# A change to a kernel

A Trainium2 kernel in raw Bass. Each change is traced through the code before it is run; then its result is given, and at the end why.

## The inputs

From the reference program:

~~~python
D_MODEL = 1024
BATCH = 1
SEQ = 256
DEPTH = 2
DEC_BATCH = 8
DEC_SEQ = 4
PAST_LEN = 1024
PAGE_SIZE = 128
N_HEADS = 8
N_KV = 2
HEAD_DIM = 64
GROUP = N_HEADS // N_KV
CMP_LEN = 32
CMP_STRIDE = 16
SEL_BLOCK = 64
N_SEL = 16
WINDOW = 512
Q_BLOCK = 128
ROPE_THETA = 10000.0
SSM_HEADS = 8
SSM_HEAD_DIM = 64
SSM_INNER = SSM_HEADS * SSM_HEAD_DIM
SSM_GROUPS = 2
SSM_STATE = 64
SSM_CONV = 4
SSM_CONV_DIM = SSM_INNER + 2 * SSM_GROUPS * SSM_STATE
SSM_CHUNK = 128
SC_DIM = 512
SC_WIDTH = 3
N_BRANCH = 3
BRANCH_DIM = 512
D_FF = 2816
N_EXPERTS = 8
TOP_K = 2
D_FF_EXPERT = 3584
N_DENSE = (DEPTH + 1) // 2
N_MOE = DEPTH // 2
EPS = 1e-6
NEG_INF = -1e30
FORCED_SCORE = 1e4
Q_DIM = N_HEADS * HEAD_DIM
KV_DIM = N_KV * HEAD_DIM
SPLITS = (Q_DIM, 6 * KV_DIM, 3 * N_HEADS, SSM_INNER, SSM_CONV_DIM, SSM_HEADS, SC_DIM, SC_DIM, SC_DIM, N_BRANCH * D_MODEL)
IN_DIM = sum(SPLITS)
kernel_name = 'nsa_ssd_shortconv_gated_hybrid_step'
~~~

The reference program's inputs, by name, type and shape:

~~~text
x_prompt: float32 [1, 256, 1024]
x_sample: float32 [8, 4, 1024]
cache_nsa_pages: float32 [2, 80, 128, 4, 2, 64]
cache_nsa_window: float32 [2, 8, 512, 2, 2, 64]
state_ssm: float32 [2, 8, 8, 64, 64]
state_ssm_conv: float32 [2, 8, 3, 768]
state_shortconv: float32 [2, 8, 2, 512]
page_table: int32 [8, 8]
norm_mix: float32 [2, 1024]
w_in: float32 [2, 1024, 7200]
q_norm: float32 [2, 64]
k_norm: float32 [2, 3, 64]
w_cmp: float32 [2, 2, 32, 64, 64]
ssm_conv_w: float32 [2, 4, 768]
ssm_conv_b: float32 [2, 768]
ssm_dt_bias: float32 [2, 8]
ssm_a_log: float32 [2, 8]
ssm_d: float32 [2, 8]
ssm_norm: float32 [2, 512]
sc_conv_w: float32 [2, 3, 512]
w_branch: float32 [2, 3, 512, 1024]
w_out: float32 [2, 1024, 1024]
norm_ffn: float32 [2, 1024]
ffn_w_gate: float32 [1, 1024, 2816]
ffn_w_up: float32 [1, 1024, 2816]
ffn_w_down: float32 [1, 2816, 1024]
moe_router: float32 [1, 1024, 8]
moe_w_gate: float32 [1, 8, 1024, 3584]
moe_w_up: float32 [1, 8, 1024, 3584]
moe_w_down: float32 [1, 8, 3584, 1024]
~~~

## The kernel

This version passes the check below. Parts that the changes do not touch are left out, as marked.

~~~python
import math
from contextlib import ExitStack
import numpy as np
import concourse.bass as bass
from concourse import mybir
D, DEPTH = 1024, 2
TP, NB, TD = 256, 8, 4
TS = NB * TD
T = TP + TS
PAST, PAGE, WIN = 1024, 128, 512
NPG = PAST // PAGE
NH, NKV, HD, GRP = 8, 2, 64, 4
STRIDE, NCS, NCP = 16, 63, 15
SEL, NMID = 64, 14
SSMI, SSMN, XBC, SC = 512, 64, 768, 512
FF, FE, NE = 2816, 3584, 8
EPS, NEG = 1e-6, -1e30
P = 128
KD = D // P
HALF = NB // 2
BPS = 16
RING = 6
MARKS = 32
SLOTF = BPS * P
NQKV, NREST = 10, 22
NCMPB = 64
MIX_BLOCKS = NQKV * KD + 2 * NCMPB + NREST * KD + 3 * KD * KD + 12 * KD + KD * KD
NFD, NFE = FF // P, FE // P
FFN_BLOCKS = NFD * 3 * KD
EXP_BLOCKS = NFE * 3 * KD
PRE_SLOTS = (2 * MIX_BLOCKS + FFN_BLOCKS) // BPS
EXP_SLOTS = EXP_BLOCKS // BPS
N_SLOTS = PRE_SLOTS + NE * EXP_SLOTS
assert (MIX_BLOCKS % BPS, FFN_BLOCKS % BPS, EXP_BLOCKS % BPS, EXP_SLOTS % RING) == (0, 0, 0, 0)
TILES = [(0, 128), (128, 128), (256, 32)]
NCHUNK = 3
def constants():
    c = {}
    eye = np.eye(P, dtype=np.float32)
    i = np.arange(P)
    c["ident"] = eye
    c["ones"] = np.ones((P, P), np.float32)
    c["head_ones"] = (i[:, None] // HD == i[None, :] // HD).astype(np.float32)
    rot = np.zeros((P, P), np.float32)
    for m in range(P):
        if m % HD < HD // 2:
            rot[m + HD // 2, m] = -1.0
        else:
            rot[m - HD // 2, m] = 1.0
    c["rot"] = rot
    row_b, row_g, row_r, row_t = i // 32, i // 16 % 2, i // 4 % 4, i % 4
    grp = row_b * 8 + row_g * 4 + row_t
    c["group_sum"] = (grp[:, None] == grp[None, :]).astype(np.float32)
    half = HD // 2
    inv = np.exp(np.float32(-math.log(10000.0)) * np.arange(half, dtype=np.float32) / np.float32(half)).astype(np.float32)
    pos = np.concatenate([np.arange(TP), PAST + np.tile(np.arange(TD), NB)]).astype(np.float32)
    ang = (pos[None, :] * inv[i % half][:, None]).astype(np.float32)
    c["cos"], c["sin"] = np.cos(ang).astype(np.float32), np.sin(ang).astype(np.float32)
    c["causal0"] = np.where(i[None, :] <= i[:, None], 0, NEG).astype(np.float32)
    c["causal1"] = np.where(np.arange(TP)[None, :] <= i[:, None] + P, 0, NEG).astype(np.float32)
    end = np.arange(NCP) * STRIDE + 31
    qp = i[:, None] + P * np.arange(2)[None, :]
    vis = end[None, None, :] <= qp[:, :, None]
    c["cmp_mask"] = np.where(vis, 0, NEG).astype(np.float32).reshape(P, -1)
    c["cmp_any"] = vis.any(-1).astype(np.float32)
    tb, tt = np.arange(TS) // TD, np.arange(TS) % TD
    new = [np.where((tb[None, :] == (row_b + HALF * h)[:, None]) & (tt[None, :] <= row_t[:, None]), 0, NEG) for h in range(2)]
    c["new_mask"] = np.concatenate(new, 1).astype(np.float32)
    c["win_mask"] = np.where(np.arange(TD)[None, :] > row_t[:, None], 0, NEG).astype(np.float32)
    c["blk_idx"] = np.broadcast_to(np.arange(1, NMID + 1, dtype=np.float32), (P, NMID))
    c["upto0"] = (i[:, None] <= i[None, :]).astype(np.float32)
    c["decay_mask0"] = ((1 - c["upto0"]) * NEG).astype(np.float32)
    same = tb[:, None] == tb[None, :]
    up = np.zeros((P, TS), np.float32)
    up[:TS] = same & (tt[:, None] <= tt[None, :])
    c["upto2"] = up
    c["decay_mask2"] = ((1 - up) * NEG).astype(np.float32)
    sb = np.zeros((P, TS), np.float32)
    sb[:TS] = same
    c["same2"] = sb
    bc = np.zeros((P, NB), np.float32)
    bc[:TS] = tb[:, None] == np.arange(NB)[None, :]
    c["in_batch"] = bc
    c["exp_rank"] = np.broadcast_to(NE - np.arange(NE, dtype=np.float32), (P, NE))
    sel = np.zeros((P, 12, P), np.float32)
    for br in range(3):
        for r in range(GRP):
            for g in range(NKV):
                sel[(g * GRP + r) * 3 + br, br * GRP + r, g * HD:(g + 1) * HD] = 1
    c["gate_sel"] = sel.reshape(P, -1)
    se = np.zeros((P, NE, P), np.float32)
    for e in range(NE):
        se[e, e] = 1
    c["exp_sel"] = se.reshape(P, -1)
    c["eps"] = np.full((P, 1), EPS, np.float32)
    return c
CONST = constants()
# ... lines 98 to 101 left out
N_CONST = _n
PAR = {"norm_mix": KD, "norm_ffn": KD, "qk_norm": 7, "conv_w": 4 * 6, "conv_b": 6, "ssm_d": 4, "ssm_norm": 4,
# ... lines 104 to 108 left out
N_PAR = _n
XBCW = 3 + TP + NB * (3 + TD)
SCW = 2 + TP + NB * (2 + TD)
def build(nc, xT_in, consts, params, wstream, page_table, kc_pages, vc_pages, slc_pages, win_kT, win_v, win_rows,
          ssm_in, conv_in, sc_in, y_out, kv_out, win_out, ssm_p_out, ssm_s_out, conv_out, sc_out):
    f32, i32 = mybir.dt.float32, mybir.dt.int32
    ALU, ACT, AX = mybir.AluOpType, mybir.ActivationFunctionType, mybir.AxisListType
    V, A = nc.vector, nc.scalar
    with ExitStack() as ctx:
        def sb(name, cols, dt=f32):
            return ctx.enter_context(nc.sbuf_tensor(name, [P, cols], dt))
        def sem(name):
            return ctx.enter_context(nc.semaphore(name))
        xT_ = sb("xT", KD * T)
        xn_ = sb("xn", KD * T)
# ... lines 124 to 127 left out
        wring = sb("wring", RING * SLOTF)
# ... lines 129 to 133 left out
        REG = 12100
        reg = sb("phase_region", REG)
        ptab = sb("ptab", NB * NPG, i32)
        def view(t, off, *dims):
            n = int(np.prod(dims))
            ap = t[:, off:off + n]
            if len(dims) == 2:
                ap = ap.rearrange("p (a b) -> p a b", b=dims[1])
            elif len(dims) == 3:
                ap = ap.rearrange("p (a b c) -> p a b c", b=dims[1], c=dims[2])
            elif len(dims) == 4:
                ap = ap.rearrange("p (a b c d) -> p a b c d", b=dims[1], c=dims[2], d=dims[3])
            return ap
        xT, xn, tmp = (view(t, 0, KD, T) for t in (xT_, xn_, tmp_))
        oN, oS, oC = (view(t, 0, 4, T) for t in (oN_, oS_, oC_))
        class Region:
            def __init__(self, at):
                self.at = at
            def __call__(self, *dims):
                ap = view(reg, self.at, *dims)
                self.at += int(np.prod(dims))
                assert self.at <= REG, self.at
                return ap
# ... lines 157 to 211 left out
        rf = Region(0)
        h = rf(NFE, T)
        cb = rf(NE, T)
        gs_ = rf(6, T)
        rl, rl2, rs1, rs2, rt = (view(reg, k * 24, 3, NE) for k in range(5))
        rm1, rm2, re, rg1, rg2 = (view(reg, 120 + k * 3, 3, 1) for k in range(5))
        combT = view(reg, 200, T)
        def C(name, rows=P):
            a, n = CONST_AT[name]
            return cst[0:rows, a:a + n]
        def PR(l, name, i=0, n=1):
            a, _ = PAR_AT[name]
            a += l * N_PAR + i
            return par[:, a:a + n]
        def bc(ap, axis, n):
            a = ap.unsqueeze(axis)
            shape = list(a.shape)
            shape[axis] = n
            return a.to_broadcast(shape)
        psum = [ctx.enter_context(nc.psum_tensor(f"bank{i}", [P, 512], f32)) for i in range(8)]
        bank_full = [sem(f"bank_full{i}") for i in range(8)]
        bank_free = [sem(f"bank_free{i}") for i in range(8)]
        w_full = [sem(f"w_full{i}") for i in range(RING)]
        w_free = [sem(f"w_free{i}") for i in range(RING)]
        pg_full = [sem(f"pg_full{i}") for i in range(3)]
        names = ("const_in x_in ptab_in table_read sq_ready std_ready xn_ready x_ready small_ready gates_ready qkv_ready "
                 "qksq_ready rq_ready qk_normed qk_ready vtok_ready kc_ready vcT_ready vc_ready smax exp_ready pt_ready otok_ready "
                 "qbd_ready scmax sc_exp pc_ready ptc_ready ssmax ss_exp pts_ready orow_ready gT_ready gB_ready attn_done "
                 "xbc_ready z_ready st_in xbcc_raw xbcc_ready scc_ready cols_ready spa sp_exp ea_ready dD_ready eb_ready seg_ready "
                 "dec_exp dec_ready tl_sub tl_ready cp_ready xdt_ready btok_ready h_ready bm_ready y_ready ysq_ready ystd_ready "
                 "oS_ready mix_done gate_sig merged_ready silu_ready h_up comb_ready combT_ready cb_ready "
                 "rl_ready re_sub re_exp kv_done hp_done hs_done cc_done win_done dve_chain act_chain pool_zero "
                 "y_done oC_ready scb_ready sc_conv hs_in").split()
        S = {n: sem(n) for n in names}
        use_of = {}
        moe_base = [0]
        MOE_USES = 2 * NFE + KD
        assert MOE_USES % 8 == 0
        def full(eng, key, it=None):
            u = use_of[key]
            n = u // 8 + 1
            eng.wait_ge(bank_full[u % 8], n if it is None else n + it * (MOE_USES // 8))
            return psum[u % 8]
        def free(key):
            return bank_free[use_of[key] % 8]
        def ready(eng, name, n):
            eng.wait_ge(S[name], n)
        FILLS = [(l, hf, what) for l in range(DEPTH) for hf in range(2) for what in ("kc", "vc", "slc0", "slc1", "win")]
        fill_dmas = {"kc": HALF * NPG, "vc": HALF * NPG, "slc0": 2 * NPG, "slc1": 2 * NPG, "win": 1 + HALF}
# ... lines 261 to 264 left out
        def page_slot(f):
            return 4096 * fill_at[f][0]
        UNITS = [(g, qt, br) for g in range(NKV) for qt in range(2) for br in range(3)]
        block = ctx.enter_context(nc.Block())
        @block.tensor
        def _(pe):
            uses = [0]
            blk = [0]
            last_slot = [-1]
            def bank(key):
                u = uses[0]
                uses[0] += 1
                use_of[key] = u
                if u >= 8:
                    pe.wait_ge(bank_free[u % 8], u // 8)
                return psum[u % 8], bank_full[u % 8]
            def wblock():
                n = blk[0]
                blk[0] += 1
                s, o = divmod(n, BPS)
                release = None
                if s != last_slot[0]:
                    pe.wait_ge(w_full[s % RING], 16 * (s // RING + 1))
                    if s > 0:
                        release = w_free[(s - 1) % RING]
                    last_slot[0] = s
                a = (s % RING) * SLOTF + o * P
                return wring[:, a:a + P], release
            def product(key, n, rhs, width=T, w=wblock):
                ps, done = bank(key)
                for k in range(n):
                    wb, release = w()
                    mm = nc.tensor.matmul(ps[:, 0:width], wb, rhs(k), start=(k == 0), stop=(k == n - 1))
                    if release is not None:
                        mm.then_inc(release, 1)
                mm.then_inc(done, 1)
            def column_sum(key, n, lhs, rhs):
                ps, done = bank(key)
                for k in range(n):
                    mm = nc.tensor.matmul(ps[:, 0:T], lhs, rhs(k), start=(k == 0), stop=(k == n - 1))
                mm.then_inc(done, 1)
            ident = C("ident")
            pe.wait_ge(S["const_in"], 32)
            for l in range(DEPTH):
# ... lines 309 to 330 left out
                nc.tensor.transpose(ps[0:24, 0:TS], gates[0:TS, 2, :], C("ident", TS)[:, 0:TS]).then_inc(done, 1)
# ... lines 332 to 518 left out
                        nc.tensor.matmul(ps[:, 0:w], C("ones", n), decay[0:n, part * 512:part * 512 + w],
                                         start=True, stop=True).then_inc(done, 1)
# ... lines 521 to 575 left out
                if l == 0:
                    for f in range(NFD):
                        product(("fg", f), KD, lambda k: xn[:, k, :])
                        product(("fu", f), KD, lambda k: xn[:, k, :])
                    pe.wait_ge(free(("fu", NFD - 1)), use_of[("fu", NFD - 1)] // 8 + 1)
                    for m in range(KD):
                        product(("fd", m), NFD, lambda k: h[:, k, :])
# ... lines 583 to 588 left out
            ready(pe, "comb_ready", 1)
            ps, done = bank(("combT",))
            for tt, (t0, n) in enumerate(TILES):
                mm = nc.tensor.transpose(ps[0:NE, t0:t0 + n], rt[0:n, tt, :], C("ident", n)[:, 0:n])
            mm.then_inc(done, 1)
            ready(pe, "combT_ready", 1)
            for e in range(NE):
                ps, done = bank(("cb", e))
                nc.tensor.matmul(ps[:, 0:T], C("exp_sel", NE)[:, e * P:(e + 1) * P], combT[0:NE, :],
                                 start=True, stop=True).then_inc(done, 1)
            base = uses[0]
            assert blk[0] == PRE_SLOTS * BPS
            with pe.Fori(0, NE) as e:
                def ebank(key, i):
                    u = base + i
                    use_of[key] = u
                    pe.wait_ge(bank_free[u % 8], e * (MOE_USES // 8) + u // 8)
                    return psum[u % 8], bank_full[u % 8]
                n = [0]
                def eproduct(key, i, nk, rhs):
                    ps, done = ebank(key, i)
                    for k in range(nk):
                        s, o = divmod(n[0], BPS)
                        n[0] += 1
                        s += PRE_SLOTS
                        if o == 0:
                            pe.wait_ge(w_full[s % RING], e * (16 * EXP_SLOTS // RING) + 16 * (s // RING + 1))
                        a = (s % RING) * SLOTF + o * P
                        mm = nc.tensor.matmul(ps[:, 0:T], wring[:, a:a + P], rhs(k), start=(k == 0), stop=(k == nk - 1))
                        if o == 0:
                            mm.then_inc(w_free[(s - 1) % RING], 1)
                    mm.then_inc(done, 1)
                for f in range(NFE):
                    eproduct(("eg", f), 2 * f, KD, lambda k: xn[:, k, :])
                    eproduct(("eu", f), 2 * f + 1, KD, lambda k: xn[:, k, :])
                u = use_of[("eu", NFE - 1)]
                pe.wait_ge(bank_free[u % 8], e * (MOE_USES // 8) + u // 8 + 1)
                for m in range(KD):
                    eproduct(("ed", m), 2 * NFE + m, NFE, lambda k: h[:, k, :])
        @block.sync
        def _(sp):
            sp.dma_start(cst[:, :], consts).then_inc(S["const_in"], 16)
            sp.dma_start(par[:, :], params).then_inc(S["const_in"], 16)
            sp.dma_start(xT_[:, :], xT_in).then_inc(S["x_in"], 16)
            def load(pos, index):
                sp.dma_start(wring[:, pos * SLOTF:(pos + 1) * SLOTF],
                             wstream[index, :, :].rearrange("a p n -> (a p) n")).then_inc(w_full[pos], 16)
            for s in range(RING):
                load(s, bass.ds(s, 1))
            rounds = (N_SLOTS - RING) // RING
            with sp.Fori(0, rounds) as i:
                for s in range(RING):
                    sp.wait_ge(w_free[s], i + 1)
                    load(s, bass.ds(i * RING + (RING + s), 1))
            for s in range(RING * (rounds + 1), N_SLOTS):
                sp.wait_ge(w_free[s % RING], s // RING)
                load(s % RING, bass.ds(s, 1))
            ready(sp, "x_ready", 4)
            sp.dma_start(y_out, xT_[:, :]).then_inc(S["y_done"], 16)
            sp.wait_ge(S["y_done"], 16)
        @block.gpsimd
        def _(pool):
            pool.dma_start(ptab[0:1, :], page_table).then_inc(S["ptab_in"], 16)
            ready(pool, "ptab_in", 16)
            n_pool = kc_pages.shape[0] // DEPTH
            def fill(f):
# ... lines 655 to 663 left out
                if what == "win":
                    pool.dma_start(view(pages, at, HALF, WIN),
                                   win_kT[l, :, hf * HALF:(hf + 1) * HALF, :]).then_inc(pg_full[pos], 16)
                    for bi in range(HALF):
                        pool.dma_start(view(pages, at + 2048 + bi * 512, 4, P),
                                       win_v[l, hf * HALF + bi]).then_inc(pg_full[pos], 16)
                    return
                src, width, b0, nb = {"kc": (kc_pages, P, 0, HALF), "vc": (vc_pages, P, 0, HALF),
# ... lines 672 to 713 left out
        def _(act):
            chain, marks = [0], [0]
            def link(ins):
                chain[0] += 1
                ins.then_inc(S["act_chain"], 1)
                act.wait_ge(S["act_chain"], chain[0])
            def copy(out, in_):
                return A.activation(out, in_, ACT.Copy)
            def evac(key, out, cols, rows=P, name=None):
                ps = full(act, key)
                src = ps[0:rows, 0:cols]
                if len(out.shape) == 3:
                    src = src.rearrange("p (a b) -> p a b", b=out.shape[2])
                copy(out, src).then_inc(free(key), 1)
            def signal(name):
                marks[0] += 1
                k = marks[0] % MARKS
                A.activation(mark[0:1, k:k + 1], eps[0:1, :], ACT.Copy).then_inc(S[name], 1)
# ... lines 732 to 735 left out
            def rms(l, which):
                A.activation(tmp_[:, :], xT_[:, :], ACT.Square).then_inc(S["sq_ready"], 1)
                ps = full(act, ("ss", l, which))
                A.activation(std[:, :], ps[:, 0:T], ACT.Sqrt, bias=eps, scale=1.0 / D).then_inc(free(("ss", l, which)), 1)
            for l in range(DEPTH):
# ... lines 741 to 842 left out
                ready(act, "y_ready", l + 1)
                A.activation(tmp[:, 0:4, :], oS, ACT.Square).then_inc(S["ysq_ready"], 1)
                ps = full(act, ("yss", l))
                A.activation(std[:, :], ps[:, 0:T], ACT.Sqrt, bias=eps, scale=1.0 / SSMI).then_inc(free(("yss", l)), 1)
# ... lines 847 to 849 left out
                for m in range(KD):
                    for k3 in range(3):
                        ps = full(act, ("gate", l, m, k3))
                        if m >= 2 and k3 == 0:
                            ready(act, "gate_sig", l * KD + m - 1)
                        A.activation(gs_[:, (m % 2) * 3 + k3, :], ps[:, 0:T], ACT.Sigmoid).then_inc(free(("gate", l, m, k3)), 1)
                ready(act, "x_ready", 2 * l + 1)
                rms(l, 1)
                if l == 0:
                    for f in range(NFD):
                        ps = full(act, ("fg", f))
                        if f >= 2:
                            act.wait_ge(free(("fu", f - 2)), use_of[("fu", f - 2)] // 8 + 1)
                        A.activation(gs_[:, f % 2, :], ps[:, 0:T], ACT.Silu).then_inc(free(("fg", f)), 1)
            ready(act, "re_sub", 1)
            A.activation(re, re, ACT.Exp).then_inc(S["re_exp"], 1)
            evac(("combT",), combT[0:NE, :], T, NE)
            signal("combT_ready")
            for e in range(NE):
                evac(("cb", e), cb[:, e, :], T)
            signal("cb_ready")
            with act.Fori(0, NE) as e:
                for f in range(NFE):
                    ps = full(act, ("eg", f), e)
                    u = use_of[("eu", f - 2 if f >= 2 else NFE - 2 + f)]
                    back = 0 if f >= 2 else MOE_USES // 8
                    act.wait_ge(bank_free[u % 8], e * (MOE_USES // 8) + (u // 8 + 1 - back))
                    A.activation(gs_[:, f % 2, :], ps[:, 0:T], ACT.Silu).then_inc(free(("eg", f)), 1)
        @block.vector
        def _(dve):
            chain, marks = [0], [0]
            def link(ins):
                chain[0] += 1
                ins.then_inc(S["dve_chain"], 1)
                dve.wait_ge(S["dve_chain"], chain[0])
            def signal(name):
                marks[0] += 1
                k = MARKS + marks[0] % MARKS
                V.memset(mark[0:1, k:k + 1], 0.0).then_inc(S[name], 1)
            def after(key):
                dve.wait_ge(free(key), use_of[key] // 8 + 1)
            dve.wait_ge(S["const_in"], 32)
            dve.wait_ge(S["x_in"], 16)
            V.memset(std[:, :], 0.0)
            V.memset(reg[:, :], 0.0).then_inc(S["pool_zero"], 1)
            def rms(l, which, w):
                dve.wait_ge(free(("ss", l, which)), use_of[("ss", l, which)] // 8 + 1)
                link(V.reciprocal(std[:, :], std[:, :]))
                for k in range(KD):
                    last = V.scalar_tensor_tensor(xn[:, k, :], xT[:, k, :], PR(l, w, k), std[:, :], ALU.mult, ALU.mult)
                last.then_inc(S["xn_ready"], 1)
                dve.wait_ge(S["xn_ready"], 2 * l + which + 1)
            for l in range(DEPTH):
# ... lines 903 to 931 left out
                    V.tensor_reduce(mx[:, n % 2, :], s, AX.X, ALU.max, negate=True).then_inc(S["smax"], 1)
# ... lines 933 to 966 left out
                    V.tensor_reduce(smx[:, 0:1], S_c[:, 0:NCS], AX.X, ALU.max, negate=True).then_inc(S["scmax"], 1)
                    ready(dve, "sc_exp", it + 1)
                    link(V.reciprocal(srs[:, 0:1], ssm[:, 0:1]))
                    V.tensor_scalar(S_c[:, 0:NCS], S_c[:, 0:NCS], srs[:, 0:1], None, ALU.mult).then_inc(S["pc_ready"], 1)
# ... lines 971 to 996 left out
                        V.tensor_reduce(smx[:, br:br + 1], S_s[:, 0:ncol + TS], AX.X, ALU.max, negate=True).then_inc(S["ssmax"], 1)
# ... lines 998 to 1027 left out
                V.tensor_copy(sp_v, tmp_[:, 0:24].rearrange("p (a b) -> p a b", a=3)).then_inc(S["attn_done"], 1)
                dve.wait_ge(S["attn_done"], l + 1)
                link(V.tensor_scalar(sp_e, sp_v, -1.0, None, ALU.mult))
                V.tensor_tensor(sp_e, sp_e, sp_v, ALU.max).then_inc(S["spa"], 1)
# ... lines 1032 to 1085 left out
                V.tensor_tensor(oC, oC, scc, ALU.mult).then_inc(S["oC_ready"], 1)
# ... lines 1087 to 1096 left out
                    V.tensor_tensor(d3, bc(up, 1, NH), bc(dta[0:n, c, :], 2, n), ALU.mult).then_inc(S["dD_ready"], 1)
# ... lines 1098 to 1100 left out
                    V.tensor_tensor(tail[0:n, :], acs[0:n, NH:], acs[0:n, 0:NH], ALU.subtract).then_inc(S["tl_sub"], 1)
# ... lines 1102 to 1107 left out
                    V.tensor_tensor(d3, d3, bc(mk, 1, NH), ALU.add).then_inc(S["seg_ready"], 1)
# ... lines 1109 to 1171 left out
                V.tensor_tensor(oS, oS, zs, ALU.mult).then_inc(S["y_ready"], 1)
# ... lines 1173 to 1194 left out
                for m in range(KD):
                    ps = full(dve, ("o", l, m))
                    V.tensor_tensor(xT[:, m, :], xT[:, m, :], ps[:, 0:T], ALU.add).then_inc(free(("o", l, m)), 1)
                signal("x_ready")
                rms(l, 1, "norm_ffn")
                if l == 0:
                    for f in range(NFD):
                        g_u = use_of[("fg", f)]
                        dve.wait_ge(bank_free[g_u % 8], g_u // 8 + 1)
                        ps = full(dve, ("fu", f))
                        V.tensor_tensor(h[:, f, :], gs_[:, f % 2, :], ps[:, 0:T], ALU.mult).then_inc(free(("fu", f)), 1)
                    for m in range(KD):
                        ps = full(dve, ("fd", m))
                        V.tensor_tensor(xT[:, m, :], xT[:, m, :], ps[:, 0:T], ALU.add).then_inc(free(("fd", m)), 1)
                    signal("x_ready")
                    after(("fd", 7))
            link(V.memset(rl, 0.0))
            ps = full(dve, ("router",))
            V.tensor_copy(rl[0:TS, 2, :], ps[0:TS, 16:24])
            V.tensor_copy(rl[:, 0:2, :], ps[:, 0:16].rearrange("p (a b) -> p a b", a=2)).then_inc(free(("router",)), 1)
            after(("router",))
            rank = bc(C("exp_rank"), 1, 3)
            def best(src, sel, m):
                link(V.tensor_reduce(m, src, AX.X, ALU.max))
                link(V.tensor_tensor(sel, src, m.to_broadcast([P, 3, NE]), ALU.is_equal))
                link(V.tensor_tensor(sel, sel, rank, ALU.mult))
                link(V.tensor_reduce(rg1, sel, AX.X, ALU.max))
                link(V.tensor_tensor(sel, rank, rg1.to_broadcast([P, 3, NE]), ALU.is_equal))
# ... lines 1223 to 1225 left out
            V.tensor_tensor(re, rm2, rm1, ALU.subtract).then_inc(S["re_sub"], 1)
# ... lines 1227 to 1232 left out
            V.tensor_tensor(rt, rt, rs2, ALU.add).then_inc(S["comb_ready"], 1)
            ready(dve, "cb_ready", 1)
            with dve.Fori(0, NE) as e:
                for f in range(NFE):
                    g_u = use_of[("eg", f)]
                    dve.wait_ge(bank_free[g_u % 8], e * (MOE_USES // 8) + g_u // 8 + 1)
                    ps = full(dve, ("eu", f), e)
                    V.tensor_tensor(h[:, f, :], gs_[:, f % 2, :], ps[:, 0:T], ALU.mult).then_inc(free(("eu", f)), 1)
                for m in range(KD):
                    ps = full(dve, ("ed", m), e)
                    V.tensor_tensor(gs_[:, 2 + m % 2, :], ps[:, 0:T], cb[:, bass.ds(e, 1), :].rearrange("p a t -> p (a t)"), ALU.mult)\
                        .then_inc(free(("ed", m)), 1)
                    u = use_of[("ed", m)]
                    dve.wait_ge(bank_free[u % 8], e * (MOE_USES // 8) + u // 8 + 1)
                    last = V.tensor_tensor(xT[:, m, :], xT[:, m, :], gs_[:, 2 + m % 2, :], ALU.add)
            signal("x_ready")
def blocks(w):
    K, N = w.shape
    return w.reshape(K // P, P, N // P, P).transpose(2, 0, 1, 3)
def head_tiles(cols):
    return cols.reshape(NKV, GRP, HD).transpose(1, 0, 2).reshape(-1)
def weight_stream(a):
    out = np.empty((N_SLOTS * BPS, P, P), np.float32)
    at = 0
    def put(b):
        nonlocal at
        b = b.reshape(-1, P, P)
        out[at:at + len(b)] = b
        at += len(b)
# ... lines 1262 to 1293 left out
def feature_cols(v, n):
    return v.reshape(-1, P).T.reshape(P, -1)
def layer_params(a):
    out = np.zeros((P, DEPTH, N_PAR), np.float32)
    def put(l, name, v):
        at, n = PAR_AT[name]
        out[:, l, at:at + n] = v.reshape(P, n)
    for l in range(DEPTH):
        put(l, "norm_mix", feature_cols(a["norm_mix"][l], KD))
        put(l, "norm_ffn", feature_cols(a["norm_ffn"][l], KD))
        qk = np.concatenate([np.tile(a["q_norm"][l], (4, 2)), np.tile(a["k_norm"][l], (1, 2))])
# ... lines 1305 to 1310 left out
        put(l, "dt_bias", np.tile(a["ssm_dt_bias"][l], (P, 1)))
        put(l, "a_log", np.tile(a["ssm_a_log"][l], (P, 1)))
# ... lines 1313 to 1318 left out
def kernel(**inputs):
# ... lines 1320 to 1324 left out
    def ext(name, arr):
        arr = np.ascontiguousarray(arr)
        arrays["in_" + name] = arr
        args.append(nc.dram_tensor("in_" + name, arr.shape, mybir.dt.from_np(arr.dtype), kind="ExternalInput").ap())
    def out(name, shape):
        args.append(nc.dram_tensor("out_" + name, shape, mybir.dt.float32, kind="ExternalOutput").ap())
# ... lines 1331 to 1362 left out
    rows = kv[:, :, 0:2].reshape(DEPTH, T, 4, NKV, HD)
# ... lines 1364 to 1377 left out
    return tuple(np.ascontiguousarray(v) for v in (
        y[:TP].reshape(1, TP, D), y[TP:].reshape(NB, TD, D), nsa_p, nsa_s, win_p, win_s, ssm_p, ssm_s,
        conv_p, conv_s, sc_p, sc_s))
~~~

## The check

Each version is built for the chip and then run in the instruction-level simulator with its race detector on. The run must end, and the outputs must be finite and agree with the reference within bounds. A version can fail by a data race, a semaphore race, a deadlock, NaN or inf, wrong values, a read of memory that it has not written, or a refusal by the build. The simulator fills memory that was never written with NaN and refuses most reads of bytes that still belong to an earlier tile.

## Change 1, to the kernel above

~~~diff
--- before.py
+++ after.py
@@ -21,6 +21,8 @@
 BPS = 16
 RING = 6
 MARKS = 32
+CAP = 96
+MAX_PASSES = NE + 2 * (TP + NB * TD) // (CAP + 1)
 SLOTF = BPS * P
 NQKV, NREST = 10, 22
 NCMPB = 64
@@ -81,6 +83,8 @@
     bc = np.zeros((P, NB), np.float32)
     bc[:TS] = tb[:, None] == np.arange(NB)[None, :]
     c["in_batch"] = bc
+    c["iota"] = np.broadcast_to(np.arange(T, dtype=np.float32), (P, T))
+    c["before"] = (i[:, None] < i[None, :]).astype(np.float32)
     c["exp_rank"] = np.broadcast_to(NE - np.arange(NE, dtype=np.float32), (P, NE))
     sel = np.zeros((P, 12, P), np.float32)
     for br in range(3):
@@ -88,10 +92,6 @@
             for g in range(NKV):
                 sel[(g * GRP + r) * 3 + br, br * GRP + r, g * HD:(g + 1) * HD] = 1
     c["gate_sel"] = sel.reshape(P, -1)
-    se = np.zeros((P, NE, P), np.float32)
-    for e in range(NE):
-        se[e, e] = 1
-    c["exp_sel"] = se.reshape(P, -1)
     c["eps"] = np.full((P, 1), EPS, np.float32)
     return c
 CONST = constants()
@@ -134,6 +134,7 @@
         REG = 12100
         reg = sb("phase_region", REG)
         ptab = sb("ptab", NB * NPG, i32)
+        passes = sb("passes", 3 * 16, i32)
         def view(t, off, *dims):
             n = int(np.prod(dims))
             ap = t[:, off:off + n]
@@ -210,12 +211,21 @@
         hs = rd(NB, GRP, HD)
         bm = rd(NB, P)
         rf = Region(0)
-        h = rf(NFE, T)
-        cb = rf(NE, T)
+        h = rf(NFD, T)
         gs_ = rf(6, T)
-        rl, rl2, rs1, rs2, rt = (view(reg, k * 24, 3, NE) for k in range(5))
-        rm1, rm2, re, rg1, rg2 = (view(reg, 120 + k * 3, 3, 1) for k in range(5))
-        combT = view(reg, 200, T)
+        rm = Region(0)
+        xtok = rm(3, D)
+        he = rm(NFE, CAP)
+        xe = rm(KD, CAP)
+        pick, pickw = rm(3, CAP), rm(3, CAP)
+        spread = rm(T)
+        yT, yS = rm(KD, CAP), rm(KD, P)
+        sg = rm(2, 2 * CAP)
+        rl, rl2, rs1, rs2, rt, rank, mask = (rm(3, NE) for k in range(7))
+        rm1, rm2, re, rg1, rg2 = (rm(3, 1) for k in range(5))
+        cnt, runs, en1, en2, en3 = (rm(NE) for k in range(5))
+        le, lei = rm(16, NE), rm(16, NE)
+        tabf = rm(3 * 16)
         def C(name, rows=P):
             a, n = CONST_AT[name]
             return cst[0:rows, a:a + n]
@@ -234,28 +244,33 @@
         w_full = [sem(f"w_full{i}") for i in range(RING)]
         w_free = [sem(f"w_free{i}") for i in range(RING)]
         pg_full = [sem(f"pg_full{i}") for i in range(3)]
-        names = ("const_in x_in ptab_in table_read sq_ready std_ready xn_ready x_ready small_ready gates_ready qkv_ready "
-                 "qksq_ready rq_ready qk_normed qk_ready vtok_ready kc_ready vcT_ready vc_ready smax exp_ready pt_ready otok_ready "
-                 "qbd_ready scmax sc_exp pc_ready ptc_ready ssmax ss_exp pts_ready orow_ready gT_ready gB_ready attn_done "
-                 "xbc_ready z_ready st_in xbcc_raw xbcc_ready scc_ready cols_ready spa sp_exp ea_ready dD_ready eb_ready seg_ready "
-                 "dec_exp dec_ready tl_sub tl_ready cp_ready xdt_ready btok_ready h_ready bm_ready y_ready ysq_ready ystd_ready "
-                 "oS_ready mix_done gate_sig merged_ready silu_ready h_up comb_ready combT_ready cb_ready "
-                 "rl_ready re_sub re_exp kv_done hp_done hs_done cc_done win_done dve_chain act_chain pool_zero "
-                 "y_done oC_ready scb_ready sc_conv hs_in").split()
+        names = ("const_in x_in ptab_in sq_ready xn_ready x_ready small_ready gates_ready qkv_ready qksq_ready "
+                 "rq_ready qk_normed qk_ready vtok_ready vcT_ready vc_ready smax exp_ready pt_ready otok_ready "
+                 "qbd_ready scmax sc_exp pc_ready ptc_ready ssmax ss_exp pts_ready orow_ready gT_ready attn_done "
+                 "xbc_ready st_in xbcc_raw xbcc_ready scc_ready cols_ready spa sp_exp ea_ready dD_ready eb_ready "
+                 "seg_ready dec_exp dec_ready tl_sub tl_ready cp_ready xdt_ready btok_ready h_ready bm_ready "
+                 "y_ready ysq_ready oS_ready mix_done gate_sig merged_ready silu_ready cnt_ready pick_ready "
+                 "table_ready zero_ready re_sub re_exp kv_done hp_done hs_done cc_done win_done dve_chain "
+                 "act_chain pool_zero y_done oC_ready scb_ready sc_conv hs_in").split()
         S = {n: sem(n) for n in names}
         use_of = {}
         moe_base = [0]
-        MOE_USES = 2 * NFE + KD
+        MOE_USES = 32
         assert MOE_USES % 8 == 0
         def full(eng, key, it=None):
             u = use_of[key]
             n = u // 8 + 1
             eng.wait_ge(bank_full[u % 8], n if it is None else n + it * (MOE_USES // 8))
             return psum[u % 8]
+        def freed(eng, key, it=None, back=0):
+            u = use_of[key]
+            n = u // 8 + 1 - back * (MOE_USES // 8)
+            eng.wait_ge(bank_free[u % 8], n if it is None else it * (MOE_USES // 8) + n)
         def free(key):
             return bank_free[use_of[key] % 8]
         def ready(eng, name, n):
             eng.wait_ge(S[name], n)
+        DOWN = ((0, 3), (3, 3), (6, 2))
         FILLS = [(l, hf, what) for l in range(DEPTH) for hf in range(2) for what in ("kc", "vc", "slc0", "slc1", "win")]
         fill_dmas = {"kc": HALF * NPG, "vc": HALF * NPG, "slc0": 2 * NPG, "slc1": 2 * NPG, "win": 1 + HALF}
         fill_at, fill_sum = {}, [0, 0, 0]
@@ -586,45 +601,113 @@
                     mm = nc.tensor.matmul(ps[0:n, NE * tt:NE * tt + NE], xn[:, k, t0:t0 + n],
                                           PR(1, "router", NE * k, NE), start=(k == 0), stop=(k == KD - 1))
             mm.then_inc(done, 1)
-            ready(pe, "comb_ready", 1)
-            ps, done = bank(("combT",))
             for tt, (t0, n) in enumerate(TILES):
-                mm = nc.tensor.transpose(ps[0:NE, t0:t0 + n], rt[0:n, tt, :], C("ident", n)[:, 0:n])
+                for hf in range(2):
+                    ps, done = bank(("xtk", tt, hf))
+                    for k in range(4):
+                        mm = nc.tensor.transpose(ps[0:n, k * P:(k + 1) * P], xn[:, 4 * hf + k, t0:t0 + n], ident)
+                    mm.then_inc(done, 1)
+            ready(pe, "cnt_ready", 1)
+            ps, done = bank(("cnt",))
+            for tt, (t0, n) in enumerate(TILES):
+                nc.tensor.matmul(ps[:, 0:NE], C("ones", n), mask[0:n, tt, :], start=(tt == 0), stop=(tt == 2))
+            for tt, (t0, n) in enumerate(TILES):
+                o = ps[0:n, NE * (tt + 1):NE * (tt + 2)]
+                for t2 in range(tt):
+                    nc.tensor.matmul(o, C("ones")[:, 0:n], mask[:, t2, :], start=(t2 == 0), stop=False)
+                mm = nc.tensor.matmul(o, C("before", n)[:, 0:n], mask[0:n, tt, :], start=(tt == 0), stop=True)
             mm.then_inc(done, 1)
-            ready(pe, "combT_ready", 1)
-            for e in range(NE):
-                ps, done = bank(("cb", e))
-                nc.tensor.matmul(ps[:, 0:T], C("exp_sel", NE)[:, e * P:(e + 1) * P], combT[0:NE, :],
-                                 start=True, stop=True).then_inc(done, 1)
+            at = [0]
+            inloop = [None]
+            def pbank(key):
+                u = base + at[0]
+                at[0] += 1
+                use_of[key] = u
+                pe.wait_ge(bank_free[u % 8], inloop[0] * (MOE_USES // 8) + u // 8)
+                return psum[u % 8], bank_full[u % 8]
+            def gather(bank_, key):
+                for hf in range(2):
+                    ps, done = bank_((key, hf))
+                    for k in range(4):
+                        for tt, (t0, n) in enumerate(TILES):
+                            c0 = (4 * hf + k) * P
+                            mm = nc.tensor.matmul(ps[:, k * CAP:(k + 1) * CAP], xtok[0:n, tt, c0:c0 + P], pick[0:n, tt, :],
+                                                  start=(tt == 0), stop=(tt == 2))
+                    mm.then_inc(done, 1)
+            def to_slots(key):
+                for hf in range(2):
+                    ps, done = pbank((key, hf))
+                    for k in range(4):
+                        mm = nc.tensor.transpose(ps[0:CAP, k * P:(k + 1) * P], yT[:, 4 * hf + k, :], ident)
+                    mm.then_inc(done, 1)
+            def scatter(key):
+                for m in range(KD):
+                    ps, done = pbank((key, m))
+                    nc.tensor.matmul(ps[:, 0:T], yS[0:CAP, m, :], spread[0:CAP, :], start=True, stop=True).then_inc(done, 1)
+            ready(pe, "pick_ready", 1)
+            gather(bank, "xe0")
+            ready(pe, "table_ready", 1)
+            n_pass = pe.value_load(passes[0:1, 32:33], min_val=NE, max_val=MAX_PASSES)
+            freed(pe, ("xe0", 1))
             base = uses[0]
             assert blk[0] == PRE_SLOTS * BPS
-            with pe.Fori(0, NE) as e:
-                def ebank(key, i):
-                    u = base + i
-                    use_of[key] = u
-                    pe.wait_ge(bank_free[u % 8], e * (MOE_USES // 8) + u // 8)
-                    return psum[u % 8], bank_full[u % 8]
-                n = [0]
-                def eproduct(key, i, nk, rhs):
-                    ps, done = ebank(key, i)
-                    for k in range(nk):
-                        s, o = divmod(n[0], BPS)
-                        n[0] += 1
-                        s += PRE_SLOTS
-                        if o == 0:
-                            pe.wait_ge(w_full[s % RING], e * (16 * EXP_SLOTS // RING) + 16 * (s // RING + 1))
-                        a = (s % RING) * SLOTF + o * P
-                        mm = nc.tensor.matmul(ps[:, 0:T], wring[:, a:a + P], rhs(k), start=(k == 0), stop=(k == nk - 1))
-                        if o == 0:
-                            mm.then_inc(w_free[(s - 1) % RING], 1)
+            with pe.Fori(0, n_pass) as i:
+                inloop[0] = i
+                nb = [0]
+                def wmul(out, rhs, start, stop):
+                    s, o = divmod(nb[0], BPS)
+                    nb[0] += 1
+                    s += PRE_SLOTS
+                    if o == 0:
+                        pe.wait_ge(w_full[s % RING], i * (16 * EXP_SLOTS // RING) + 16 * (s // RING + 1))
+                    a = (s % RING) * SLOTF + o * P
+                    mm = nc.tensor.matmul(out, wring[:, a:a + P], rhs, start=start, stop=stop)
+                    if o == 0:
+                        mm.then_inc(w_free[(s - 1) % RING], 1)
+                    return mm
+                def gate_up(q):
+                    ps, done = pbank(("gu", q))
+                    for f in range(2):
+                        for part in range(2):
+                            c0 = (2 * part + f) * CAP
+                            for k in range(KD):
+                                mm = wmul(ps[:, c0:c0 + CAP], xe[:, k, :], k == 0, k == KD - 1)
                     mm.then_inc(done, 1)
-                for f in range(NFE):
-                    eproduct(("eg", f), 2 * f, KD, lambda k: xn[:, k, :])
-                    eproduct(("eu", f), 2 * f + 1, KD, lambda k: xn[:, k, :])
-                u = use_of[("eu", NFE - 1)]
-                pe.wait_ge(bank_free[u % 8], e * (MOE_USES // 8) + u // 8 + 1)
-                for m in range(KD):
-                    eproduct(("ed", m), 2 * NFE + m, NFE, lambda k: h[:, k, :])
+                use_of[("dn", 2)] = base + MOE_USES - 1
+                use_of[("xe", 1)] = base + MOE_USES - 4
+                use_of[("sp", 2)] = base + 16
+                freed(pe, ("xe", 1), i, 1)
+                gate_up(0)
+                gate_up(1)
+                freed(pe, ("dn", 2), i, 1)
+                to_slots("yt")
+                gate_up(2)
+                gate_up(3)
+                freed(pe, ("yt", 1), i)
+                freed(pe, ("sp", 2), i, 1)
+                scatter("sc")
+                for tt, (t0, n) in enumerate(TILES):
+                    ps, done = pbank(("sp", tt))
+                    nc.tensor.transpose(ps[0:CAP, 0:P], pickw[:, tt, :], ident).then_inc(done, 1)
+                for q in range(4, NFE // 2):
+                    gate_up(q)
+                pe.wait_ge(S["pick_ready"], i + 2)
+                gather(pbank, "xe")
+                freed(pe, ("gu", NFE // 2 - 1), i)
+                for d, (m0, nm) in enumerate(DOWN):
+                    ps, done = pbank(("dn", d))
+                    for m in range(nm):
+                        for k in range(NFE):
+                            mm = wmul(ps[:, m * CAP:(m + 1) * CAP], he[:, k, :], k == 0, k == NFE - 1)
+                    mm.then_inc(done, 1)
+                assert at[0] == MOE_USES and nb[0] == EXP_BLOCKS
+                assert (use_of[("dn", 2)], use_of[("xe", 1)], use_of[("sp", 2)]) == (base + 31, base + 28, base + 16)
+            inloop[0] = n_pass - 1
+            freed(pe, ("dn", 2), n_pass - 1)
+            to_slots("yt_last")
+            freed(pe, ("yt_last", 1), n_pass - 1)
+            freed(pe, ("sp", 2), n_pass - 1)
+            scatter("sc_last")
         @block.sync
         def _(sp):
             sp.dma_start(cst[:, :], consts).then_inc(S["const_in"], 16)
@@ -635,14 +718,29 @@
                              wstream[index, :, :].rearrange("a p n -> (a p) n")).then_inc(w_full[pos], 16)
             for s in range(RING):
                 load(s, bass.ds(s, 1))
-            rounds = (N_SLOTS - RING) // RING
+            known = PRE_SLOTS + RING
+            rounds = (known - RING) // RING
             with sp.Fori(0, rounds) as i:
                 for s in range(RING):
                     sp.wait_ge(w_free[s], i + 1)
                     load(s, bass.ds(i * RING + (RING + s), 1))
-            for s in range(RING * (rounds + 1), N_SLOTS):
+            for s in range(RING * (rounds + 1), known):
                 sp.wait_ge(w_free[s % RING], s // RING)
                 load(s % RING, bass.ds(s, 1))
+            ready(sp, "table_ready", 1)
+            n_pass = sp.value_load(passes[0:1, 32:33], min_val=NE, max_val=MAX_PASSES)
+            def pass_slots(i, ex, first, last):
+                for s in range(first, last):
+                    pos = (PRE_SLOTS + s) % RING
+                    sp.wait_ge(w_free[pos], i * (EXP_SLOTS // RING) + (PRE_SLOTS + s) // RING)
+                    load(pos, bass.ds(ex * EXP_SLOTS + (PRE_SLOTS + s), 1))
+            with sp.Fori(0, n_pass - 1) as i:
+                ex = sp.value_load(passes[0:1, bass.ds(i, 1)], min_val=0, max_val=NE - 1)
+                pass_slots(i, ex, RING, EXP_SLOTS)
+                ex2 = sp.value_load(passes[0:1, bass.ds(i + 1, 1)], min_val=0, max_val=NE - 1)
+                pass_slots(i + 1, ex2, 0, RING)
+            ex = sp.value_load(passes[0:1, bass.ds(n_pass - 1, 1)], min_val=0, max_val=NE - 1)
+            pass_slots(n_pass - 1, ex, RING, EXP_SLOTS)
             ready(sp, "x_ready", 4)
             sp.dma_start(y_out, xT_[:, :]).then_inc(S["y_done"], 16)
             sp.wait_ge(S["y_done"], 16)
@@ -863,18 +961,43 @@
                         A.activation(gs_[:, f % 2, :], ps[:, 0:T], ACT.Silu).then_inc(free(("fg", f)), 1)
             ready(act, "re_sub", 1)
             A.activation(re, re, ACT.Exp).then_inc(S["re_exp"], 1)
-            evac(("combT",), combT[0:NE, :], T, NE)
-            signal("combT_ready")
-            for e in range(NE):
-                evac(("cb", e), cb[:, e, :], T)
-            signal("cb_ready")
-            with act.Fori(0, NE) as e:
-                for f in range(NFE):
-                    ps = full(act, ("eg", f), e)
-                    u = use_of[("eu", f - 2 if f >= 2 else NFE - 2 + f)]
-                    back = 0 if f >= 2 else MOE_USES // 8
-                    act.wait_ge(bank_free[u % 8], e * (MOE_USES // 8) + (u // 8 + 1 - back))
-                    A.activation(gs_[:, f % 2, :], ps[:, 0:T], ACT.Silu).then_inc(free(("eg", f)), 1)
+            for tt, (t0, n) in enumerate(TILES):
+                for hf in range(2):
+                    evac(("xtk", tt, hf), xtok[0:n, tt, 512 * hf:512 * hf + 512], 512, n)
+            def take(key, out, rows, cols, it):
+                ps = full(act, key, it)
+                src = ps[0:rows, 0:cols]
+                if len(out.shape) == 3:
+                    src = src.rearrange("p (a b) -> p a b", b=out.shape[2])
+                copy(out, src).then_inc(free(key), 1)
+            def take_slots(key, it):
+                for hf in range(2):
+                    take((key, hf), yS[0:CAP, 4 * hf:4 * hf + 4, :], CAP, 512, it)
+            def take_gather(key, it):
+                for hf in range(2):
+                    take((key, hf), xe[:, 4 * hf:4 * hf + 4, :], P, 4 * CAP, it)
+            ready(act, "zero_ready", 1)
+            take_gather("xe0", None)
+            ready(act, "table_ready", 1)
+            n_pass = act.value_load(passes[0:1, 32:33], min_val=NE, max_val=MAX_PASSES)
+            with act.Fori(0, n_pass) as i:
+                def silu(q):
+                    ps = full(act, ("gu", q), i)
+                    freed(act, ("gu", q - 2 if q >= 2 else NFE // 2 - 2 + q), i, 0 if q >= 2 else 1)
+                    A.activation(sg[:, q % 2, :], ps[:, 0:2 * CAP], ACT.Silu).then_inc(S["silu_ready"], 1)
+                silu(0)
+                silu(1)
+                take_slots("yt", i)
+                silu(2)
+                silu(3)
+                for tt, (t0, n) in enumerate(TILES):
+                    take(("sp", tt), spread[0:CAP, t0:t0 + n], CAP, n, i)
+                for q in range(4, NFE // 2):
+                    silu(q)
+                take_gather("xe", i)
+                for d, (m0, nm) in enumerate(DOWN):
+                    take(("dn", d), yT[:, m0:m0 + nm, :], P, nm * CAP, i)
+            take_slots("yt_last", n_pass - 1)
         @block.vector
         def _(dve):
             chain, marks = [0], [0]
@@ -1213,16 +1336,17 @@
             V.tensor_copy(rl[0:TS, 2, :], ps[0:TS, 16:24])
             V.tensor_copy(rl[:, 0:2, :], ps[:, 0:16].rearrange("p (a b) -> p a b", a=2)).then_inc(free(("router",)), 1)
             after(("router",))
-            rank = bc(C("exp_rank"), 1, 3)
+            prefer = bc(C("exp_rank"), 1, 3)
             def best(src, sel, m):
                 link(V.tensor_reduce(m, src, AX.X, ALU.max))
                 link(V.tensor_tensor(sel, src, m.to_broadcast([P, 3, NE]), ALU.is_equal))
-                link(V.tensor_tensor(sel, sel, rank, ALU.mult))
+                link(V.tensor_tensor(sel, sel, prefer, ALU.mult))
                 link(V.tensor_reduce(rg1, sel, AX.X, ALU.max))
-                link(V.tensor_tensor(sel, rank, rg1.to_broadcast([P, 3, NE]), ALU.is_equal))
+                link(V.tensor_tensor(sel, prefer, rg1.to_broadcast([P, 3, NE]), ALU.is_equal))
             best(rl, rs1, rm1)
             link(V.scalar_tensor_tensor(rl2, rs1, NEG, rl, ALU.mult, ALU.add))
             best(rl2, rs2, rm2)
+            V.tensor_tensor(mask, rs1, rs2, ALU.add).then_inc(S["cnt_ready"], 1)
             V.tensor_tensor(re, rm2, rm1, ALU.subtract).then_inc(S["re_sub"], 1)
             ready(dve, "re_exp", 1)
             link(V.tensor_scalar(rg1, re, 1.0, None, ALU.add))
@@ -1230,21 +1354,67 @@
             link(V.tensor_tensor(rg2, re, rg1, ALU.mult))
             link(V.tensor_tensor(rt, rs1, rg1.to_broadcast([P, 3, NE]), ALU.mult))
             link(V.tensor_tensor(rs2, rs2, rg2.to_broadcast([P, 3, NE]), ALU.mult))
-            V.tensor_tensor(rt, rt, rs2, ALU.add).then_inc(S["comb_ready"], 1)
-            ready(dve, "cb_ready", 1)
-            with dve.Fori(0, NE) as e:
-                for f in range(NFE):
-                    g_u = use_of[("eg", f)]
-                    dve.wait_ge(bank_free[g_u % 8], e * (MOE_USES // 8) + g_u // 8 + 1)
-                    ps = full(dve, ("eu", f), e)
-                    V.tensor_tensor(h[:, f, :], gs_[:, f % 2, :], ps[:, 0:T], ALU.mult).then_inc(free(("eu", f)), 1)
+            link(V.tensor_tensor(rt, rt, rs2, ALU.add))
+            ps = full(dve, ("cnt",))
+            link(V.tensor_copy(cnt, ps[:, 0:NE]))
+            V.tensor_copy(rank[0:TS, 2, :], ps[0:TS, 3 * NE:4 * NE])
+            V.tensor_copy(rank[:, 0:2, :], ps[:, NE:3 * NE].rearrange("p (a b) -> p a b", a=2)).then_inc(free(("cnt",)), 1)
+            freed(dve, ("cnt",))
+            link(V.scalar_tensor_tensor(rank, rank, 1000.0, mask, ALU.add, ALU.mult))
+            link(V.tensor_scalar(rank, rank, -1000.0, None, ALU.add))
+            link(V.tensor_scalar(runs, cnt, float(CAP), 1.0, ALU.is_gt, ALU.add))
+            link(V.tensor_scalar(en1, cnt, 2.0 * CAP, None, ALU.is_gt))
+            link(V.tensor_tensor(runs, runs, en1, ALU.add))
+            src = runs
+            for step, dst in ((1, en1), (2, en2), (4, en3)):
+                V.tensor_copy(dst[:, 0:step], src[:, 0:step])
+                link(V.tensor_tensor(dst[:, step:NE], src[:, step:NE], src[:, 0:NE - step], ALU.add))
+                src = dst
+            link(V.tensor_tensor(le, bc(en3, 1, 16), bc(C("iota")[:, 0:16], 2, NE), ALU.is_le))
+            link(V.tensor_reduce(tabf[:, 0:16], le, AX.X, ALU.add))
+            link(V.tensor_scalar(tabf[:, 0:16], tabf[:, 0:16], NE - 1.0, None, ALU.min))
+            link(V.tensor_tensor(lei, le, bc(runs, 1, 16), ALU.mult))
+            link(V.tensor_reduce(tabf[:, 16:32], lei, AX.X, ALU.add))
+            link(V.tensor_tensor(tabf[:, 16:32], C("iota")[:, 0:16], tabf[:, 16:32], ALU.subtract))
+            link(V.tensor_scalar(tabf[:, 16:32], tabf[:, 16:32], float(CAP), 2.0 * CAP, ALU.mult, ALU.min))
+            V.tensor_copy(tabf[:, 32:33], en3[:, NE - 1:NE])
+            link(V.memset(tabf[:, 33:48], 0.0))
+            V.tensor_copy(passes[0:1, :], tabf[0:1, :]).then_inc(S["table_ready"], 1)
+            ready(dve, "table_ready", 1)
+            def make_pick(i):
+                ex = dve.value_load(passes[0:1, bass.ds(i, 1)], min_val=0, max_val=NE - 1)
+                slot = dve.value_load(passes[0:1, bass.ds(i + 16, 1)], min_val=0, max_val=2 * CAP)
+                for tt, (t0, n) in enumerate(TILES):
+                    mine = rank[0:n, tt, bass.ds(ex, 1)]
+                    slots = C("iota", n)[:, bass.ds(slot, CAP)]
+                    V.tensor_scalar(pickw[0:n, tt, :], slots, mine, rt[0:n, tt, bass.ds(ex, 1)], ALU.is_equal, ALU.mult)
+                    last = V.tensor_scalar(pick[0:n, tt, :], slots, mine, None, ALU.is_equal)
+                last.then_inc(S["pick_ready"], 1)
+            V.memset(yT, 0.0)
+            link(V.memset(pickw, 0.0))
+            V.memset(spread, 0.0).then_inc(S["zero_ready"], 1)
+            make_pick(0)
+            n_pass = dve.value_load(passes[0:1, 32:33], min_val=NE, max_val=MAX_PASSES)
+            def add_scatter(key, it):
                 for m in range(KD):
-                    ps = full(dve, ("ed", m), e)
-                    V.tensor_tensor(gs_[:, 2 + m % 2, :], ps[:, 0:T], cb[:, bass.ds(e, 1), :].rearrange("p a t -> p (a t)"), ALU.mult)\
-                        .then_inc(free(("ed", m)), 1)
-                    u = use_of[("ed", m)]
-                    dve.wait_ge(bank_free[u % 8], e * (MOE_USES // 8) + u // 8 + 1)
-                    last = V.tensor_tensor(xT[:, m, :], xT[:, m, :], gs_[:, 2 + m % 2, :], ALU.add)
+                    ps = full(dve, (key, m), it)
+                    last = V.tensor_tensor(xT[:, m, :], xT[:, m, :], ps[:, 0:T], ALU.add)
+                    last.then_inc(free((key, m)), 1)
+            with dve.Fori(0, n_pass) as i:
+                def up(q):
+                    dve.wait_ge(S["silu_ready"], i * (NFE // 2) + q + 1)
+                    ps = full(dve, ("gu", q), i)
+                    V.tensor_tensor(he[:, 2 * q:2 * q + 2, :], sg[:, q % 2, :].rearrange("p (a b) -> p a b", a=2),
+                                    ps[:, 2 * CAP:4 * CAP].rearrange("p (a b) -> p a b", a=2), ALU.mult)\
+                        .then_inc(free(("gu", q)), 1)
+                for q in range(4):
+                    up(q)
+                add_scatter("sc", i)
+                full(dve, ("sp", 2), i)
+                make_pick(i + 1)
+                for q in range(4, NFE // 2):
+                    up(q)
+            add_scatter("sc_last", n_pass - 1)
             signal("x_ready")
 def blocks(w):
     K, N = w.shape
~~~

### Trace

1. The diff, hunk by hunk.
- Constants: `CAP = 96`, `MAX_PASSES`; `iota` and `before` added, `exp_sel` removed.
- SBUF: `passes`, 48 int32 columns.
- Region: `h` shrinks to `rf(NFD, T)`, so `gs_` moves; new region `rm` holds `xtok`, `he`, `xe`, `pick`, `pickw`, `spread`, `yT`, `yS`, `sg` and the router scratch.
- Semaphores: `comb_ready`, `combT_ready`, `cb_ready` and others go; `cnt_ready`, `pick_ready`, `table_ready`, `zero_ready` come. `MOE_USES = 32`; helper `freed`.
- PE: token-major transposes `xtk`, counts `cnt`, gather `xe0`, then a loop of `n_pass` passes and a tail.
- SP: weights loaded up to `known`, then by the table.
- ACT: evacuations of `xtk`, `xe0`, the pass loop, the tail.
- DVE: `mask`, ranks, the pass table, `make_pick`, pass loop, tail.

2. Space in `rm`, in columns: `xtok` 3072, `he` 2688 (5760), `xe` 768 (6528), two picks 576 (7104), `spread` 288 (7392), `yT` 768 (8160), `yS` 1024 (9184), `sg` 384 (9568), seven of 24 (9736), five of 3 (9751), five of 8 (9791), two of 128 (10047), `tabf` 48 (10095). This is below `REG` 12100. The constants shrink by 1024-288-128 columns, more than `passes` adds.

3. `gs_` moves from 10368..12096 to 6336..8064, and the mix phase also writes it. Does a state still being stored lie there? The views and output DMAs are in omitted lines, so this stays undecided and carries no weight.

4. Pass table. Every expert has `runs` of 1 plus one above 96 and one above 192. With 576 picks at most 576//97 = 5 extra passes occur, so `n_pass` is 8 to 13. The prefix sums with steps 1, 2, 4 give inclusive sums in `en3`; counting `en3 <= i` gives the expert, capped at 7. Slot is (i-start)*96 capped at 192, and 192+96 = 288 fits `iota`. Entry `i + 1 + 16` is at most 29 of 48. `rank` becomes -1000 where `mask` is 0. Each dependent small step is linked. The arithmetic closes.

5. Weight ring. `PRE_SLOTS` = (2*736+528)/16 = 125 and `EXP_SLOTS` = 42. SP knows slots up to 130, the first six of expert 0, and pass 0 is always expert 0. Slot 130 waits `w_free[4] >= 21`; slots 4, 10, ..., 124 give 21 releases, the last by PE's first `wmul` on slot 125. Slot 125 is loaded by round 19 of the loop, so there is no cycle. In `pass_slots`, s=6, i=0 has position 5 and waits 131//6 = 21: slots 5 to 125, 21 releases. Pass i adds 7 per position, matching 42/6. The largest index is 7*42+125+41 = 460 of 461.

6. Banks within a pass: gu0-1 at 0-1, `yt` 2-3, gu2-3 at 4-5, `sc` 6-13, `sp` 14-16, gu4-13 at 17-26, `xe` 27-28, `dn` 29-31. That is 32, and the predeclared 16, 28 and 31 agree. Each use has one free: DVE for `gu` and `sc`, ACT for the others. Four frees per bank per pass match `MOE_USES // 8`. The tail at base+32 with `n_pass - 1` continues the count.

7. Can the pass deadlock? `sc` at index 8 needs bank 0, freed by `up(0)`; index 10 needs `yt`, freed by ACT after `silu(1)`; `sp` at 14 needs `sc` 0 added. DVE then waits for `sp` 2, makes pick i+1, and `gather` waits `pick_ready` i+2. Every producer is earlier in its queue. Closed.

8. Buffers inside the loop. `sg`: ACT waits for gu q-2 freed, DVE waits `silu_ready` at i*14+q+1; this also keeps ACT and DVE from reading one PSUM bank at once. `pick`: DVE waits for `sp` 2, behind the earlier gather in PE order; the Trainium skill's TensorE page says MATMULs start and complete in program order. `he`: `up(0)` of pass i+1 waits for gu0, issued after all `dn` of pass i. `yT`, `yS`, `spread` follow the same pattern, and their zeros precede `pick_ready` on DVE.

9. PSUM accumulation. `gate_up`, `gather`, `dn` and `cnt` put several column groups in one bank, but each group ends before the next `start`. The skill's PSUM page says `first_mm` clears bits over the bank and leaves data, so finished columns survive. Closed.

10. Prologue, buffer `xtok`. Writers: ACT, `evac(("xtk", tt, hf), xtok[0:n, tt, 512 * hf:512 * hf + 512], 512, n)`, six instructions, each incrementing only its `bank_free`. Reader: PE, `gather(bank, "xe0")`, matmul on `xtok[0:n, tt, c0:c0 + P]`. What makes PE wait for ACT? The printed wait is `ready(pe, "pick_ready", 1)`, incremented by DVE at the end of `make_pick(0)`.

11. Does `pick_ready` imply the evacuations transitively? DVE's only wait on ACT here is `ready(dve, "re_exp", 1)`. On ACT, `re_exp` is incremented by the Exp placed before the `xtk` evacuations, so it covers none of them. DVE later waits for the `cnt` bank (PE), its own chain, `freed(dve, ("cnt",))` (its own increment) and `table_ready` (its own). `zero_ready` goes the other way, DVE to ACT. No path there.

12. Do the bank waits supply the order? Let router be use R. Then `xtk` is R+1..R+6, `cnt` R+7, `xe0` R+8 and R+9. `bank()` waits for the use eight earlier: R+8 waits for router, freed by DVE; R+9 waits for `xtk` (0,0) only. The first gather, hf=0, reads `xtok` columns 0..511 of all three tiles with no evacuation awaited. The second reads 512..1023, while only columns 0..511 of tile 0 are covered.

13. Does a later wait arrive in time? `freed(pe, ("xe", 1), i, 1)` at i=0 is use base-4 = R+6, `xtk` (2,1), which would cover all six, but it stands inside the loop after the gather. `freed(pe, ("xe0", 1))` also follows the gather. The removed `combT_ready` and `cb_ready` have no counterpart for `xtok`. In time, DVE's chain of several dozen small operations may well outlast the six copies, so the values could come out right, but nothing orders the accesses.

14. Remaining places. `xe` is ordered by `freed(pe, ("xe0", 1))`. `mask` is ordered by `cnt_ready`. `passes` is read after `table_ready` by PE, SP, ACT and DVE. The dynamic scalar operands in `make_pick` share fp32; the Trainium skill does not say that a register offset there is refused.

15. Forecast: the unordered write of `xtok` by ACT and read by PE in the `xe0` gather is present on every schedule and should be reported by the race detector before the passes begin. The moved `gs_` is only a possible second fault. The expected failure is a data race on SBUF.

Verdict before the run: it fails with a data race (chance of passing: 10 in 100).

### Result

The version failed with a data race.

~~~text
RaceCondition: Single-core race (core 0)
READ(phase_region) without proper synchronization with prior op WRITE(phase_region) which is Activation instruction #470, but this READ is only synchronized with Activation instructions through #469.
Prior Instruction I-7569 : ACT Activation wait:S[bank_full5]>=65 out=[dt.float32@phase_region_set:[[12100, 128], [1, 512]]] in=[dt.float32@bank5_set:[[512, 128], [1, 512]], 0, 1, 0] func=ActivationFunctionType.Copy  update:S[bank_free5]++1
Current Instruction I-4351 :  PE Matmult wait:S[bank_free4]>=65 out=[dt.float32@bank4_set:[[512, 128], [1, 96]]] in=[dt.float32@phase_region_set+6528:[[12100, 128], [1, 96]], dt.float32@phase_region_set:[[12100, 128], [1, 128]]] start_tensor_calc=True stop_tensor_calc=False tile_size=(128, 128) tile_position=(0, 0) 
~~~

## Trying a fix

Steps 10 to 12 found this fault. Activation #470 is the bank 5 `xtk` evacuation into `xtok`; the waiting matmul is the first `xe0` gather, on bank 4, ordered only through #469. The gather needs a wait for the last evacuation, ("xtk", 2, 1), which ACT runs after the others.

~~~diff
--- before.py
+++ after.py
@@ -646,4 +646,5 @@
                     nc.tensor.matmul(ps[:, 0:T], yS[0:CAP, m, :], spread[0:CAP, :], start=True, stop=True).then_inc(done, 1)
             ready(pe, "pick_ready", 1)
+            freed(pe, ("xtk", 2, 1))
             gather(bank, "xe0")
             ready(pe, "table_ready", 1)
~~~

The sixth evacuation releases its bank after the other five, so one wait covers all of `xtok`. ACT reaches it after `re_exp`, which needs nothing from the gather, so no cycle arises; the next increment of that bank comes from the pass loop, after this wait. No space or count changes. What remains is the pass loop, which the failed run had not entered: a second fault there could still show. Chance of passing: 80 in 100.

The patched version passed the check.

The pass confirms that the `xtok` race is gone and that the passes and the tail hold in the simulator; the patched version was not run on a chip. The patch cures: the copies are now ordered before the read. It gives up one overlap: the first gather bank reads columns 0..511 only, yet also waits for the copy of ("xtk", 2, 1), columns 512..1023.

## Why change 1 failed

The rule is in the message and the code: PE may read `xtok` only after a wait that covers the ACT copies writing it. Before the change `combT` had such an edge, ACT's `signal("combT_ready")` and PE's wait for it.

A chip would be exposed too: the Trainium skill's architecture page calls unsynced access to the same memory by independent engines a real hazard. Whether the copies usually finish in time was not run.

The trace in hindsight. Steps 10 to 13 decided it and hold. Step 8 is false in part: "`yT`, `yS`, `spread` follow the same pattern, and their zeros": `yS` gets no memset there; only `yT`, `pickw` and `spread` do. `take_slots("yt", i)` writes `yS` before `scatter` reads it, so the conclusion stands. Step 3 rested on left-out lines; since the patched version keeps the moved `gs_` and passes, that doubt is settled for the simulator, not for a chip. The register offsets of step 14 build and run in the patched version.

To carry over. When a change adds a buffer written by one engine and read by another, check that a wait of the reader ahead of each read covers every write of the bytes it reads; a signal from a third engine counts only if it is itself ordered after those writes, directly or through further waits.
